# FFN up-projection start-up: early second-block weights moved to the first raw buffer, token-sum order rearranged, statistics area packed

A Trainium2 kernel in raw Bass, reviewed for correctness before it was run.

## The reference

~~~python
import math
import jax, jax.numpy as jnp
from jax import lax
import numpy as np
D_MODEL = 1024
BATCH = 1
SEQ = 1024
DEPTH = 1
HEAD_DIM = 128
ATTN_GROUPS = ((128, 1), (512, 4), (2048, 16))
N_GROUPS = 3
HEADS_PER_GROUP = 4
ATTN_QKV_W = N_GROUPS * HEADS_PER_GROUP * HEAD_DIM
ATTN_OUT = HEADS_PER_GROUP * HEAD_DIM
CONV_CH = 512
CONV_WIDTH = 31
N_MEM = 256
N_XHEADS = 4
XATTN_W = N_XHEADS * HEAD_DIM
N_BRANCH = 3
D_FF = 2816
FFN_CONV_WIDTH = 3
N_BUCKETS = 32
MAX_DISTANCE = 2048
N_REL_HEADS = N_GROUPS * HEADS_PER_GROUP
RMS_EPS = 1e-6
LN_EPS = 1e-5
N_IN = 3 * ATTN_QKV_W + 2 * CONV_CH + XATTN_W + N_BRANCH * D_MODEL
IN_SPLITS = (ATTN_QKV_W, 2 * ATTN_QKV_W, 3 * ATTN_QKV_W,
             3 * ATTN_QKV_W + CONV_CH, 3 * ATTN_QKV_W + 2 * CONV_CH,
             3 * ATTN_QKV_W + 2 * CONV_CH + XATTN_W)
kernel_name = "hybrid_gated_dilated_conformer_block"
def rms_norm(x, w, eps=RMS_EPS):
    xf = x.astype(jnp.float32)
    y = xf * lax.rsqrt(jnp.mean(xf * xf, axis=-1, keepdims=True) + eps)
    return (y * w.astype(jnp.float32)).astype(x.dtype)
def layer_norm(x, w, b, eps=LN_EPS):
    xf = x.astype(jnp.float32)
    mu = jnp.mean(xf, axis=-1, keepdims=True)
    xc = xf - mu
    y = xc * lax.rsqrt(jnp.mean(xc * xc, axis=-1, keepdims=True) + eps)
    return (y * w.astype(jnp.float32) + b.astype(jnp.float32)).astype(x.dtype)
def causal_depthwise_conv(x, w, b):
    K, C = w.shape
    y = lax.conv_general_dilated(
        x, w[:, None, :].astype(x.dtype), window_strides=(1,), padding=[(K - 1, 0)],
        dimension_numbers=("NWC", "WIO", "NWC"), feature_group_count=C)
    return y + b.astype(x.dtype)
def t5_bucket(dist):
    max_exact = N_BUCKETS // 2
    d = jnp.maximum(dist.astype(jnp.float32), 1.0)
    large = max_exact + (jnp.log(d / max_exact) / math.log(MAX_DISTANCE / max_exact)
                         * (N_BUCKETS - max_exact)).astype(jnp.int32)
    large = jnp.minimum(large, N_BUCKETS - 1)
    return jnp.where(dist < max_exact, dist, large)
def dilated_window_attention(q, k, v, bias_cols, window, dilation):
    B, S, H, Dh = q.shape
    n = window // dilation
    span = n * dilation
    s_pad = -(-S // span) * span
    nb = s_pad // span
    def to_blocks(a):
        a = jnp.pad(a, ((0, 0), (0, s_pad - S), (0, 0), (0, 0)))
        a = a.reshape(B, nb * n, dilation, H, Dh).transpose(0, 2, 1, 3, 4)
        return a.reshape(B, dilation, nb, n, H, Dh)
    def with_prev(a):
        prev = jnp.pad(a, ((0, 0), (0, 0), (1, 0), (0, 0), (0, 0), (0, 0)))[:, :, :-1]
        return jnp.concatenate([prev, a], axis=3)
    qb = to_blocks(q)
    kk = with_prev(to_blocks(k))
    vv = with_prev(to_blocks(v))
    qi = jnp.arange(n)[:, None]
    kj = jnp.arange(2 * n)[None, :]
    step = qi + n - kj
    band = (step >= 0) & (step <= n)
    not_before_start = (jnp.arange(nb)[:, None, None] > 0) | (kj[None] >= n)
    mask = band[None] & not_before_start
    bucket = t5_bucket(jnp.clip(step, 0, None) * dilation)
    bias = jnp.transpose(bias_cols[bucket].astype(jnp.float32), (2, 0, 1))
    scores = jnp.einsum("brnqhd,brnkhd->brnhqk", qb, kk).astype(jnp.float32) * (Dh ** -0.5) + bias
    scores = jnp.where(mask[:, None], scores, -jnp.inf)
    m = jnp.max(scores, axis=-1, keepdims=True)
    p = jnp.exp(scores - m)
    l = jnp.sum(p, axis=-1, keepdims=True)
    o = jnp.einsum("brnhqk,brnkhd->brnqhd", p.astype(v.dtype), vv).astype(jnp.float32)
    l_t = jnp.swapaxes(l[..., 0], 3, 4)
    lse_t = jnp.swapaxes((m + jnp.log(l))[..., 0], 3, 4)
    o = o / l_t[..., None]
    def from_blocks(a):
        a = a.reshape(B, dilation, nb * n, H, -1).transpose(0, 2, 1, 3, 4)
        return a.reshape(B, s_pad, H, -1)[:, :S]
    return from_blocks(o), from_blocks(lse_t[..., None])[..., 0]
def memory_cross_attention(zq, mem, mem_norm_w, w_mem_kv, xq_norm_w, xk_norm_w):
    B, S, _ = zq.shape
    mem_n = rms_norm(mem, mem_norm_w)
    kv = mem_n @ w_mem_kv
    mk, mv = jnp.split(kv, 2, axis=-1)
    mk = rms_norm(mk.reshape(B, -1, N_XHEADS, HEAD_DIM), xk_norm_w)
    mv = mv.reshape(B, -1, N_XHEADS, HEAD_DIM)
    q = rms_norm(zq.reshape(B, S, N_XHEADS, HEAD_DIM), xq_norm_w)
    s = jnp.einsum("bshd,bmhd->bhsm", q, mk).astype(jnp.float32) * (HEAD_DIM ** -0.5)
    p = jax.nn.softmax(s, axis=-1).astype(mv.dtype)
    o = jnp.einsum("bhsm,bmhd->bshd", p, mv)
    return o.reshape(B, S, XATTN_W)
def setup_inputs(seed: int = 0) -> dict:
    key = jax.random.key(seed)
    ks = iter(jax.random.split(key, 32))
    nrm = lambda shape, scale: scale * jax.random.normal(next(ks), shape, jnp.float32)
    L = DEPTH
    return {
        "x": nrm((BATCH, SEQ, D_MODEL), 1.0),
        "mem": nrm((BATCH, N_MEM, D_MODEL), 1.0),
        "rel_bias_table": nrm((N_BUCKETS, N_REL_HEADS), 0.2),
        "attn_norm_w": 1.0 + nrm((L, D_MODEL), 0.02),
        "w_in": nrm((L, D_MODEL, N_IN), D_MODEL ** -0.5),
        "b_gate": nrm((L, N_BRANCH * D_MODEL), 0.02),
        "q_norm_w": 1.0 + nrm((L, N_GROUPS, HEAD_DIM), 0.02),
        "k_norm_w": 1.0 + nrm((L, N_GROUPS, HEAD_DIM), 0.02),
        "w_attn_o": nrm((L, ATTN_OUT, D_MODEL), ATTN_OUT ** -0.5),
        "conv_dw_w": nrm((L, CONV_WIDTH, CONV_CH), CONV_WIDTH ** -0.5),
        "conv_dw_b": nrm((L, CONV_CH), 0.02),
        "conv_ln_w": 1.0 + nrm((L, CONV_CH), 0.02),
        "conv_ln_b": nrm((L, CONV_CH), 0.02),
        "w_conv_o": nrm((L, CONV_CH, D_MODEL), CONV_CH ** -0.5),
        "mem_norm_w": 1.0 + nrm((L, D_MODEL), 0.02),
        "w_mem_kv": nrm((L, D_MODEL, 2 * XATTN_W), D_MODEL ** -0.5),
        "xq_norm_w": 1.0 + nrm((L, HEAD_DIM), 0.02),
        "xk_norm_w": 1.0 + nrm((L, HEAD_DIM), 0.02),
        "w_cross_o": nrm((L, XATTN_W, D_MODEL), XATTN_W ** -0.5),
        "w_out": nrm((L, D_MODEL, D_MODEL), D_MODEL ** -0.5),
        "ffn_norm_w": 1.0 + nrm((L, D_MODEL), 0.02),
        "w_up": nrm((L, D_MODEL, 2 * D_FF), D_MODEL ** -0.5),
        "ffn_conv_w": nrm((L, FFN_CONV_WIDTH, 2 * D_FF), FFN_CONV_WIDTH ** -0.5),
        "ffn_conv_b": nrm((L, 2 * D_FF), 0.02),
        "w_down": nrm((L, D_FF, D_MODEL), D_FF ** -0.5),
    }
def reference(x, mem, rel_bias_table, attn_norm_w, w_in, b_gate, q_norm_w, k_norm_w, w_attn_o,
              conv_dw_w, conv_dw_b, conv_ln_w, conv_ln_b, w_conv_o, mem_norm_w, w_mem_kv,
              xq_norm_w, xk_norm_w, w_cross_o, w_out, ffn_norm_w, w_up, ffn_conv_w, ffn_conv_b,
              w_down):
    B, S, _ = x.shape
    h = x
    for l in range(DEPTH):
        xn = rms_norm(h, attn_norm_w[l])
        z = xn @ w_in[l]
        zq, zk, zv, zc_val, zc_gate, zx_q, zg = jnp.split(z, IN_SPLITS, axis=-1)
        q = rms_norm(zq.reshape(B, S, N_GROUPS, HEADS_PER_GROUP, HEAD_DIM), q_norm_w[l][:, None, :])
        k = rms_norm(zk.reshape(B, S, N_GROUPS, HEADS_PER_GROUP, HEAD_DIM), k_norm_w[l][:, None, :])
        v = zv.reshape(B, S, N_GROUPS, HEADS_PER_GROUP, HEAD_DIM)
        outs, lses = [], []
        for g, (win, dil) in enumerate(ATTN_GROUPS):
            cols = rel_bias_table[:, g * HEADS_PER_GROUP:(g + 1) * HEADS_PER_GROUP]
            o_g, lse_g = dilated_window_attention(q[:, :, g], k[:, :, g], v[:, :, g], cols, win, dil)
            outs.append(o_g)
            lses.append(lse_g)
        wts = jax.nn.softmax(jnp.stack(lses), axis=0)
        attn = jnp.sum(wts[..., None] * jnp.stack(outs), axis=0).astype(x.dtype)
        y_attn = attn.reshape(B, S, ATTN_OUT) @ w_attn_o[l]
        u = zc_val * jax.nn.sigmoid(zc_gate)
        u = causal_depthwise_conv(u, conv_dw_w[l], conv_dw_b[l])
        u = jax.nn.silu(layer_norm(u, conv_ln_w[l], conv_ln_b[l]))
        y_conv = u @ w_conv_o[l]
        y_cross = memory_cross_attention(zx_q, mem, mem_norm_w[l], w_mem_kv[l],
                                         xq_norm_w[l], xk_norm_w[l]) @ w_cross_o[l]
        gates = jax.nn.sigmoid((zg + b_gate[l]).astype(jnp.float32)).astype(x.dtype)
        gates = gates.reshape(B, S, N_BRANCH, D_MODEL)
        merged = gates[:, :, 0] * y_attn + gates[:, :, 1] * y_conv + gates[:, :, 2] * y_cross
        h = h + merged @ w_out[l]
        hn = rms_norm(h, ffn_norm_w[l])
        up = causal_depthwise_conv(hn @ w_up[l], ffn_conv_w[l], ffn_conv_b[l])
        a, gt = jnp.split(up, 2, axis=-1)
        h = h + (jax.nn.silu(gt) * a) @ w_down[l]
    return h
_drawn_inputs = setup_inputs
def setup_inputs(seed=0):
    import zlib
    import numpy as np
    out = dict(_drawn_inputs(seed))
    spreads = {}
    factors = {'rel_bias_table': 4.21,
     'attn_norm_w': 6.904,
     'b_gate': 8.0,
     'q_norm_w': 8.0,
     'k_norm_w': 8.0,
     'conv_dw_b': 22.068,
     'conv_ln_w': 33.485,
     'conv_ln_b': 35.491,
     'mem_norm_w': 8.0,
     'xq_norm_w': 8.0,
     'xk_norm_w': 8.0,
     'ffn_norm_w': 15.25,
     'ffn_conv_b': 15.006}
    for name, (base, spread) in spreads.items():
        noise = np.random.default_rng([zlib.crc32(name.encode()), seed]).standard_normal(out[name].shape)
        drawn = base * np.exp(spread * noise) if base else spread * noise
        out[name] = __import__('jax').numpy.asarray(drawn.astype(out[name].dtype))
    for name, factor in factors.items():
        out[name] = (out[name] * factor).astype(out[name].dtype)
    return out
~~~

## The kernel before

This version passed the check below.

Parts that the change does not touch are left out, as marked.

~~~python
import math
from contextlib import ExitStack
import numpy as np
import concourse.bass as bass
from concourse import mybir
F32 = mybir.dt.float32
F32R = mybir.dt.float32r
ALU = mybir.AluOpType
ACT = mybir.ActivationFunctionType
AX = mybir.AxisListType
P = 128
S = 1024
D = 1024
NT = S // P
KT = D // P
CW = 512
HD = 128
NH = 4
NG = 3
DIL = (1, 4, 16)
STEPS = 128
SPACING = (1, 4, 8)
CONV_W = 31
CONV_CH = 512
FT = CONV_CH // P
N_MEM = 256
MT = N_MEM // P
D_FF = 2816
NU = D_FF // P
N_BUCKETS = 32
MAX_DISTANCE = 2048
RMS_EPS = 1e-6
LN_EPS = 1e-5
MASKED = -1e30
RING = 8
LINE = 384
V_ATTN_NORM = 0
V_MEM_NORM = V_ATTN_NORM + KT
V_FFN_NORM = V_MEM_NORM + KT
V_GATE_B = V_FFN_NORM + KT
V_QNORM = V_GATE_B + 3 * KT
V_KNORM = V_QNORM + NG
V_XQ = V_KNORM + NG
V_XK = V_XQ + 1
V_DW_B = V_XK + 1
V_LN_W = V_DW_B + FT
V_LN_B = V_LN_W + FT
ROWS_A = V_LN_B + FT
V_FB = ROWS_A
V_FW = V_FB + 2 * NU
V_DW = V_FW + 3 * 2 * NU
NV = V_DW + FT * CONV_W
assert ROWS_A + 2 * NU <= P and NV <= CW
V_QS = NV
NVECS = NV + NG + 1
SLOTS_GROUP = 3 * RING
BASE_MEM = 0
BASE_ATT = BASE_MEM + 2 * RING
BASE_GLU = BASE_ATT + NG * SLOTS_GROUP
BASE_CROSS = BASE_GLU + 2 * RING
SLOTS_BRANCH = 3 * RING
BASE_BRANCH = BASE_CROSS + RING
BASE_WOUT = BASE_BRANCH + 3 * SLOTS_BRANCH
BASE_UP = BASE_WOUT + 2 * RING
BASE_DOWN = BASE_UP
COL_Q, COL_K, COL_V = 0, NG * CW, 2 * NG * CW
COL_VAL = 3 * NG * CW
COL_GLU = COL_VAL + CONV_CH
COL_XQ = COL_GLU + CONV_CH
COL_GATE = COL_XQ + CW
def bias_constants():
    onehot = np.zeros((N_BUCKETS + 1, NG * LINE), np.float32)
    exact = N_BUCKETS // 2
    for g in range(NG):
        for i in range(LINE):
# ... lines 76 to 79 left out
            else:
                large = exact + int(np.float32(math.log(max(d, 1) / exact) / math.log(MAX_DISTANCE / exact)
                                               * (N_BUCKETS - exact)))
                row = d if d < exact else min(large, N_BUCKETS - 1)
            onehot[row, g * LINE + i] = 1.0
    return onehot
def build(nc, x, mem, rel_bias_table, attn_norm_w, w_in, b_gate, q_norm_w, k_norm_w, w_attn_o, conv_dw_w,
# ... lines 87 to 93 left out
    with ctx:
# ... lines 95 to 99 left out
        whi = at("whi", RING * slot_bytes, [RING, CW], F32R)
        wlo = at("wlo", 2 * RING * slot_bytes, [RING, CW], F32R)
        ACTS = 3 * RING * slot_bytes
        act_hi = at("act_hi", ACTS, [KT, S], F32R)
        act_lo = at("act_lo", ACTS + KT * S * 4, [KT, S], F32R)
        SMALL = ACTS + 2 * KT * S * 4
        ident = at("ident", SMALL, [P])
        mirror_sb = at("mirror_sb", SMALL + 512, [P])
        vecs = at("vecs", SMALL + 1024, [NVECS])
        STATS = SMALL + 1024 + (NVECS * 4 + 63) // 64 * 64
        sumsq = at("sumsq", STATS, [NT])
        meansq = at("meansq", STATS + 32, [NT])
        rstd = at("rstd", STATS + 64, [2, NT])
        minus_half = at("minus_half", STATS + 128, [NT])
        softstat = at("softstat", STATS + 160, [4, 2, NH])
        recip_l = at("recip_l", STATS + 288, [2, NH])
        moments = at("moments", STATS + 320, [2, 8])
        ln_sums = at("ln_sums", STATS + 384, [6])
        row_sumsq = at("row_sumsq", STATS + 416, [NT + MT])
        row_meansq = at("row_meansq", STATS + 480, [NT + MT])
        row_scale = at("row_scale", STATS + 544, [NT + MT])
        FREE = (STATS + 544 + 64 + P - 1) // P * P
        psum = ctx.enter_context(nc.psum_tensor("psum", [P, 8, CW], F32))
        def banks(b, n=2):
            return psum[:, b:b + n, :].rearrange("p b c -> p (b c)")
        bias_lines = nc.dram_tensor("bias_lines", (NG, NH, LINE), F32).ap()
        group_out = [nc.dram_tensor(f"group_out{g}", (S, NH * HD + 2 * NH), F32).ap() for g in range(NG)]
        h_dram = nc.dram_tensor("h_scratch", (S, D), F32).ap()
        def sem(name):
            return ctx.enter_context(nc.semaphore(name))
        w_loaded = [sem(f"w_loaded{p}") for p in range(RING)]
# ... lines 131 to 133 left out
        def load_slot(sp, turn, pos, src):
            if not (isinstance(turn, int) and turn == 0):
                sp.wait_ge(w_lo[pos % 2], 4 * (turn - 1) + pos // 2 + 1)
            sp.dma_start(stage[:, pos, :], src).then_inc(w_loaded[pos], 16)
        def split_hi(act, turn, pos):
            act.wait_ge(w_loaded[pos], 16 * (turn + 1))
            if not (isinstance(turn, int) and turn == 0):
                act.wait_ge(w_freed, RING * (turn - 1) + pos + 1)
            nc.scalar.copy(whi[:, pos, :], stage[:, pos, :]).then_inc(w_hi, 1)
# ... lines 143 to 176 left out
        def three(pe, dst, lhs, rhs, first, last):
            nc.tensor.matmul(dst, lhs[1], rhs[0], start=first, stop=False, skip_group_check=True)
            nc.tensor.matmul(dst, lhs[0], rhs[1], start=False, stop=False, skip_group_check=True)
            return nc.tensor.matmul(dst, lhs[0], rhs[0], start=False, stop=last, skip_group_check=True)
# ... lines 181 to 237 left out
        def rows_act_squares(act, r, which, ready):
            for t in which:
                ready(act, t)
                if r.tile0 + t >= 1:
                    act.wait_ge(row_ss, r.tile0 + t)
                nc.scalar.activation(r.junk[:], r.rows[:, t, :], ACT.Square,
                                     accum_out=row_sumsq[:, r.stat + t:r.stat + t + 1]).then_inc(row_ss, 1)
        def rows_pool(pool, r, b):
            s = slice(r.stat + b * r.batch, r.stat + (b + 1) * r.batch)
            pool.wait_ge(row_ss, r.tile0 + (b + 1) * r.batch)
            nc.gpsimd.tensor_scalar(row_meansq[:, s], row_sumsq[:, s], 1.0 / D, RMS_EPS, ALU.mult,
                                    ALU.add).then_inc(row_ms, 1)
# ... lines 250 to 296 left out
        MEM_KV = [("mk_hi", [NH, N_MEM]), ("mk_lo", [NH, N_MEM]), ("mv_hi", [MT, CW]), ("mv_lo", [MT, CW])]
        new_kv = [at("new_" + name, FREE + 74752 + i * 4096, shape, F32R) for i, (name, shape) in enumerate(MEM_KV)]
        kv_dram = [nc.dram_tensor(name, [P] + shape, F32).ap() for name, shape in MEM_KV]
# ... lines 300 to 412 left out
        def memory_stage():
# ... lines 414 to 429 left out
            def scalar(act):
                rows_act_squares(act, mr, range(MT), lambda e, t: e.wait_ge(mem_loaded, 16))
                act.wait_ge(vecs_ready, 1)
                for k in range(KT):
# ... lines 434 to 491 left out
            def tensor(pe):
                pe.wait_ge(ident_loaded, 16)
                pe.wait_ge(row_scaled, MT)
                for k in range(4):
                    rows_pe_bank(pe, mr, 0, k)
# ... lines 497 to 504 left out
                def bias_line(g):
# ... lines 506 to 510 left out
                    nc.tensor.matmul(psum[0:NH, 3, 0:LINE], table_aug[0:N_BUCKETS + 1, g * NH:(g + 1) * NH],
                                     onehot_sb[0:N_BUCKETS + 1, g * LINE:(g + 1) * LINE],
                                     start=True, stop=True).then_inc(lines_mm, 1)
                def mem_when_cut(k):
                    pe.wait_ge(row_lo, mr.bank0 + k + 1)
# ... lines 516 to 521 left out
                def between_values(t, k):
                    if k == (1, 5)[t]:
                        norm_pe(pe, t, t, mem_qn)
                    if (k >= 4) == (t == 0):
                        pe.wait_ge(row_scaled, xr.tile0 + NT // 2)
                        rows_pe_bank(pe, xr, 0, (k + 4) % KT)
                token_gemm(pe, MT, 1, mem_tiles[0], True, False, lambda k: between_values(0, k))
# ... lines 529 to 551 left out
        X_ROWS = FREE + 65536 + FT * (S + 32) * 4 + 2 * S * 4
# ... lines 553 to 575 left out
        N_TILES = len(tiles)
        assert tiles[NT - 1].index == 2 * MT + NT - 1
        A_Q = NG * NT
        A_ALL = A_Q + NT
        GROUP_TILES = range(0, N_TILES - NT)
        CROSS_TILES = range(N_TILES - NT, N_TILES)
# ... lines 582 to 625 left out
        act_pair = (act_hi, act_lo)
        def gate_features(pe, before, slots, step=None, start=0):
            for f in range(start, 4):
                n = before + f
# ... lines 630 to 643 left out
        PAD = CONV_W - 1
# ... lines 645 to 656 left out
        HEAD = 7
        REST = CONV_W - HEAD
# ... lines 659 to 661 left out
        N_CONV = len(conv_list)
        assert sorted(conv_list) == sorted(sum(conv_taps, []))
        conv_sum = [acc[:], acc_odd[:], acc[:], acc_odd[:]]
        def conv_step(dve, n):
# ... lines 666 to 677 left out
            else:
                step = nc.vector.scalar_tensor_tensor(u[:, f, 0:S] if tap == 0 else total, src, w, total,
                                                      ALU.mult, ALU.add)
            step.then_inc(conv_done, 1)
        conv_steps = iter(range(N_CONV))
        def conv(dve, count):
            for _, n in zip(range(count), conv_steps):
                conv_step(dve, n)
        def tiles_pe(pe, part, filler):
            first, end = part[0], part[-1] + 1
            for i in range(first, end + 4):
                if i < end:
# ... lines 690 to 695 left out
                    if 2 <= i <= 3:
                        pe.wait_ge(row_scaled, xr.tile0 + NT)
                        between = lambda k: None if k % 2 else rows_pe_bank(pe, xr, 1, (i - 2) * 4 + k // 2)
                    token_gemm(pe, tl.index, tl.turn, tl.lhs, tl.t == 0, tl.last, between)
# ... lines 700 to 851 left out
        def tiles_dve(dve, part, free_time):
            first, end = part[0], part[-1] + 1
            for i in range(first, end + 4):
# ... lines 855 to 877 left out
                if tl:
# ... lines 879 to 891 left out
                    nc.vector.tensor_reduce(softstat[:, tl.a % 4, 1, :], src, AX.X, ALU.max,
                                            negate=True).then_inc(m_done, 1)
                tl = tile_of(part, i, "KQX")
                if tl:
# ... lines 896 to 915 left out
        def attention_stage():
            def sync(sp):
                sp.wait_ge(hn_lo, MT)
                sp.wait_ge(gemm_freed, 2 * MT)
                for src, dst in zip(new_kv, kv_dram):
                    sp.dma_start(dst, src[:].bitcast(F32)).then_inc(kv_stored, 16)
# ... lines 922 to 1031 left out
        LN_STEPS = [5 + 11 * q // 2 for q in range(NT)]
# ... lines 1033 to 1176 left out
        PREP_STEPS = NT + 2
        SIGMOID_AFTER = (2, 5, 7)
        NOTHING = (lambda e, q: None,) * 4
        prepare = [NOTHING, (channels_norm_pe, channels_norm_act, channels_norm_dve, channels_norm_pool),
                   (groups_mean_pe, groups_mean_act, groups_mean_dve, lambda e, q: None)]
        POOL_SUMS = (4, 5, 6)
# ... lines 1183 to 1194 left out
        CONV_GATES = (14, 32)
        CONV_VALUES = 3
# ... lines 1197 to 1318 left out
        H_BATCH = 2
        HB = H_BATCH * P
# ... lines 1321 to 1323 left out
        turn_o = BASE_WOUT // RING
        io = 2 * MT + N_TILES
        hr = Rows(xr, h_rows, banks(4), NT, H_BATCH, V_FFN_NORM, act_hi, act_lo)
        T_DOWN = BASE_DOWN // RING
        HALF_K = KT // 2
        xt = [at(f"xt{b}", FREE + off, [KT, HB]) for b, off in enumerate((86016, 0, 8192, 16384))]
        T_BYTES = HALF_K * CW * 4
        t2, t3, t4 = ([at(f"t{n}_{part}", (2 * i + j) * T_BYTES, [HALF_K, CW], F32R)
                       for j, part in enumerate(("hi", "lo"))] for i, n in enumerate((2, 3, 4)))
        t1_raw = at("t1_raw", ACTS + KT * S * 4, [KT, S])
        K1, K2 = slice(0, HALF_K), slice(HALF_K, KT)
        N1, N2 = slice(0, CW), slice(CW, S)
        b11, t1, b21, b22 = ([act_hi[:, k, n], act_lo[:, k, n]] for k, n in ((K1, N1), (K1, N2), (K2, N1), (K2, N2)))
        moving = {1: b11, 2: b21, 3: b22, 4: t4, 5: t1, 6: t2, 7: t3}
        U_W = FREE + 32768
        u_raw = [at(f"u_raw{par}", U_W + par * 8192, [2, KT, P]) for par in range(2)]
        u_hi = at("u_hi", U_W + 16384, [7, HALF_K, P], F32R)
        u_lo = at("u_lo", U_W + 16384 + 14336, [7, HALF_K, P], F32R)
        u_sums = at("u_sums", U_W + 45056, [4, HALF_K, P])
        u_next = [at("u_next_hi", U_W + 45056, [2, HALF_K, P], F32R),
                  at("u_next_lo", U_W + 45056 + 4096, [2, HALF_K, P], F32R)]
        yg = at("yg", FREE, [S])
        yv = at("yv", FREE + 4096, [S])
        g_buf = [at(f"g_buf{par}", FREE + 8192 + par * 4096, [S]) for par in range(2)]
        value = at("value", FREE + 16384, [S])
        s1, q1, q2 = (at(name, FREE + 24576 + i * 2048, [CW]) for i, name in enumerate(("s1", "q1", "q2")))
        gated_dram = nc.dram_tensor("gated_scratch", (NU * P, S), F32).ap()
        BANK_A, BANK_B, BANK_E = (0, 4), (1, 5), (2, 3)
        H_LAST_BANKS = (2, 3, 6, 7)
        h_last = [sem("h_last_act"), sem("h_last_dve")]
        h_raw = sem("h_raw")
        t_sum = sem("t_sum")
        t_hi = sem("t_hi")
        t_lo = sem("t_lo")
        up_p = {i: sem(f"up_p{i}") for i in range(1, 8)}
        up_hi = {i: sem(f"up_hi{i}") for i in range(1, 8)}
        up_lo = {i: sem(f"up_lo{i}") for i in range(1, 8)}
# ... lines 1361 to 1388 left out
        def h_act_raw(act, b):
            for k in range(KT):
                act.wait_ge(row_tr, hr.bank0 + b * KT + k + 1)
                nc.scalar.activation(xt[b][:, k, :], psum[:, (2, 3, 6, 7)[k % 4], 0:HB], ACT.Copy,
                                     scale=vecs[:, V_FFN_NORM + k:V_FFN_NORM + k + 1]).then_inc(h_raw, 1)
        def h_last_act(act, k):
            act.wait_ge(row_tr, hr.bank0 + 3 * KT + (k | 1) + 1)
            nc.scalar.activation(xt[3][:, k, :], psum[:, H_LAST_BANKS[k // 2], k % 2 * HB:(k % 2 + 1) * HB], ACT.Copy,
                                 scale=vecs[:, V_FFN_NORM + k:V_FFN_NORM + k + 1]).then_inc(h_last[0], 1)
        def h_last_dve(dve, k):
            dve.wait_ge(row_tr, hr.bank0 + 3 * KT + (k | 1) + 1)
            nc.vector.tensor_scalar(xt[3][:, k, :], psum[:, H_LAST_BANKS[k // 2], k % 2 * HB:(k % 2 + 1) * HB],
                                    vecs[:, V_FFN_NORM + k:V_FFN_NORM + k + 1], None, ALU.mult).then_inc(h_last[1], 1)
# ... lines 1402 to 1408 left out
        H_PARTS = [(0, K1), (0, K2), (1, K1), (1, K2), (2, K2), (3, K2)]
        def h_act_hi(act, which):
            for n in which:
# ... lines 1412 to 1414 left out
                else:
                    for part in h_last:
                        act.wait_ge(part, HALF_K)
                nc.scalar.copy(act_hi[:, k, h_cols(b)], xt[b][:, k, :]).then_inc(row_hi, 1)
        def h_dve_lo(dve, which):
            for n in which:
                b, k = H_PARTS[n]
                dve.wait_ge(row_hi, hr.bank0 + n + 1)
                nc.vector.tensor_tensor(act_lo[:, k, h_cols(b)], xt[b][:, k, :], act_hi[:, k, h_cols(b)].bitcast(F32),
                                        ALU.subtract).then_inc(row_lo, 1)
        def t_cols(q):
            return slice(q * HB, (q + 1) * HB)
        def t_raw(i, q):
            if i == 1:
                return t1_raw[:, K1, CW + q * HB:CW + (q + 1) * HB]
            return {2: xt[q][:, K1, :], 3: xt[q + 2][:, K1, :], 4: xt[q][:, K2, :]}[i]
        def t_half(i, part, q):
            return moving[{1: 5, 2: 6, 3: 7, 4: 4}[i]][part][:, :, t_cols(q)]
        T_SUMS = [(i, q) for q in range(2) for i in (1, 2, 3, 4)]
        T_HALVES = [(2, 0), (3, 0), (1, 0), (4, 0), (2, 1), (3, 1), (1, 1), (4, 1)]
        def t_dve_sum(dve, i, q):
            near, far = xt[q], xt[q + 2]
            if i == 1:
                if q == 0:
                    dve.wait_ge(h_raw, 3 * KT)
                else:
                    for part in h_last:
                        dve.wait_ge(part, HALF_K)
                a, b = far[:, K1, :], near[:, K1, :]
            elif i == 2:
                dve.wait_ge(t_sum, T_SUMS.index((1, q)) + 1)
                a, b = far[:, K2, :], t_raw(1, q)
            elif i == 3:
                a, b = far[:, K2, :], far[:, K1, :]
            else:
                dve.wait_ge(t_sum, T_SUMS.index((2, q)) + 1)
                a, b = xt[q][:, K2, :], t_raw(2, q)
            nc.vector.tensor_tensor(t_raw(i, q), a, b, ALU.subtract).then_inc(t_sum, 1)
        def t_act_hi(act, which):
            for i, q in which:
                act.wait_ge(t_sum, T_SUMS.index((i, q)) + 1)
                if i in (3, 4):
                    act.wait_ge(w_freed, BASE_DOWN)
                nc.scalar.copy(t_half(i, 0, q), t_raw(i, q)).then_inc(t_hi, 1)
        def t_dve_lo(dve, which):
            for i, q in which:
                dve.wait_ge(t_hi, T_HALVES.index((i, q)) + 1)
                nc.vector.tensor_tensor(t_half(i, 1, q), t_raw(i, q), t_half(i, 0, q).bitcast(F32),
                                        ALU.subtract).then_inc(t_lo, 1)
        def up_param(base, kind, U):
            col = base + kind * NU + U
            return vecs[:, bass.ds(col, 1)]
        up_cols = w_up.rearrange("(k p) (h c) -> p h k c", p=P, h=2)
        def up_load(sp, U, par):
            if not (isinstance(U, int) and U < 2):
                sp.wait_ge(up_lo[4], U - 1)
            for kind in range(2):
                sp.dma_start(u_raw[par][:, kind], up_cols[:, kind, :, bass.ds(U * P, P)]).then_inc(raw_loaded[par], 16)
        S_OF = {5: 0, 6: 1, 7: 2, 3: 3}
        def up_block(par, i):
            kind, k = {1: (1, K1), 2: (1, K2), 4: (0, K2)}[i]
            return u_raw[par][:, kind, k, :]
        def up_source(par, i):
            return u_sums[:, S_OF[i]] if i in S_OF else up_block(par, i)
        def up_slot(i, part, ahead=False):
            return u_next[part][:, i - 1] if ahead else (u_hi, u_lo)[part][:, i - 1]
        def up_act_hi(act, U, half_U, par, i, ahead=False):
            first = isinstance(U, int) and U == 0
            if i in S_OF:
                act.wait_ge(up_sum, 4 * U + S_OF[i] + 1)
            else:
                act.wait_ge(raw_loaded[par], 32 * half_U + 32)
            if ahead:
                for n in S_OF:
                    act.wait_ge(up_lo[n], 1)
            elif not first:
                act.wait_ge(up_p[i], U)
            nc.scalar.copy(up_slot(i, 0, ahead), up_source(par, i)).then_inc(up_hi[i], 1)
        def up_dve_lo(dve, U, par, i, ahead=False):
            dve.wait_ge(up_hi[i], U + 1)
            nc.vector.tensor_tensor(up_slot(i, 1, ahead), up_source(par, i), up_slot(i, 0, ahead).bitcast(F32),
                                    ALU.subtract).then_inc(up_lo[i], 1)
        def up_dve_sum(dve, U, half_U, par, s):
            value_low = u_raw[par][:, 0, K1, :]
            if not (isinstance(U, int) and U == 0):
                dve.wait_ge(up_lo[(5, 6, 7, 3)[s]], U)
                if s < 2:
                    dve.wait_ge(up_sum, 4 * U + (-2 if s == 0 else 0))
            if s == 0:
                dve.wait_ge(raw_loaded[par], 32 * half_U + 32)
                if isinstance(U, int) and U == 1:
                    dve.wait_ge(up_p[1], 2)
                    dve.wait_ge(up_p[2], 2)
                ins = nc.vector.tensor_tensor(u_sums[:, 0], value_low, up_block(par, 4), ALU.add)
            elif s == 1:
                dve.wait_ge(up_sum, 4 * U + 1)
                ins = nc.vector.tensor_tensor(u_sums[:, 1], u_sums[:, 0], up_block(par, 1), ALU.subtract)
            elif s == 2:
                ins = nc.vector.tensor_tensor(u_sums[:, 2], up_block(par, 1), value_low, ALU.subtract)
            else:
                dve.wait_ge(up_sum, 4 * U + 2)
                ins = nc.vector.tensor_tensor(u_sums[:, 3], up_block(par, 2), u_sums[:, 1], ALU.subtract)
            ins.then_inc(up_sum, 1)
        def up_s1(act, U, par):
            first = isinstance(U, int) and U == 0
            act.wait_ge(up_p[1], U + 1)
            if not first:
                act.wait_ge(c11_done, U)
            nc.scalar.copy(s1[:], psum[:, BANK_A[par], :]).then_inc(s1_done, 1)
        def up_q1(act, U, par):
            first = isinstance(U, int) and U == 0
            act.wait_ge(up_p[6], U + 1)
            if not first:
                act.wait_ge(c21_done, U)
            nc.scalar.copy(q1[:], psum[:, BANK_A[par], :]).then_inc(q1_done, 1)
        def up_q2(act, U, par):
            first = isinstance(U, int) and U == 0
            act.wait_ge(up_p[5], U + 1)
            if not first:
                act.wait_ge(c22_done, U)
            nc.scalar.copy(q2[:], psum[:, BANK_A[par], :]).then_inc(q2_done, 1)
        def up_c12(act, U, par):
            act.wait_ge(up_p[3], U + 1)
            nc.scalar.copy(yg[:, N2], psum[:, BANK_A[par], :]).then_inc(c12_done, 1)
        def up_c11(dve, U, par):
            dve.wait_ge(up_p[2], U + 1)
            dve.wait_ge(s1_done, U + 1)
            if not (isinstance(U, int) and U == 0):
                dve.wait_ge(tap_g, 2 * U)
            nc.vector.tensor_tensor(yg[:, N1], psum[:, BANK_B[par], :], s1[:], ALU.add).then_inc(c11_done, 1)
        def up_c22(dve, U, par):
            dve.wait_ge(up_p[7], U + 1)
            dve.wait_ge(q2_done, U + 1)
            if not (isinstance(U, int) and U == 0):
                dve.wait_ge(tap_v, 2 * U)
            nc.vector.tensor_tensor(yv[:, N2], psum[:, BANK_E[par], :], q2[:], ALU.add).then_inc(c22_done, 1)
        def up_c21(dve, U, par):
            dve.wait_ge(up_p[4], U + 1)
            nc.vector.tensor_tensor(yv[:, N1], psum[:, BANK_E[par], :], q1[:], ALU.add).then_inc(c21_done, 1)
        def up_base(act, kind, U, half_U, par):
            if kind:
                act.wait_ge(c11_done, U + 1)
                act.wait_ge(c12_done, U + 1)
                if not (isinstance(U, int) and U < 2):
                    act.wait_ge(gated_stored[par], 16 * half_U)
            else:
                act.wait_ge(c21_done, U + 1)
                if not (isinstance(U, int) and U == 0):
                    act.wait_ge(gated_done, U)
            met(act)
# ... lines 1565 to 1588 left out
        def up_mul(pe, U, par, i, ahead=False, between=None):
            pe.wait_ge(up_lo[i], U + 1)
            bank = (BANK_B if i == 2 else BANK_E if i in (7, 4) else BANK_A)[par]
            for k in range(HALF_K):
                mm = three(pe, psum[:, bank, :], [up_slot(i, part, ahead)[:, k, :] for part in range(2)],
                           [half[:, k, :] for half in moving[i]], k == 0 and i in (1, 2, 7), k == HALF_K - 1)
                if k == HALF_K - 1:
                    mm.then_inc(up_p[i], 1)
                if between:
                    between(k)
        def up_pe_1(pe, U, par, ahead=False, between=None):
            if not (isinstance(U, int) and U < 2):
                pe.wait_ge(c12_done, U - 1)
# ... lines 1602 to 1622 left out
        def w_out_stage():
# ... lines 1624 to 1634 left out
            def tensor(pe):
                pe.wait_ge(sig_done, 4 + 3 * KT)
                for j in range(2):
                    for t in range(NT):
# ... lines 1639 to 1646 left out
                        if j == 1 and t in (4, 5):
                            b = t - 4
                            pe.wait_ge(row_scaled, hr.tile0 + (b + 1) * H_BATCH)
                            between = lambda k: h_pe_bank(pe, b, k)
                        if j == 1 and t == 7:
                            def between(k):
                                if k == 0:
                                    pe.wait_ge(row_scaled, hr.tile0 + 3 * H_BATCH)
                                h_pe_bank(pe, 2, k)
                        token_gemm(pe, io + j * NT + t, turn_o + j, lhs, t == 0, t == NT - 1, between)
            def scalar(act):
# ... lines 1658 to 1660 left out
                for i in (1, 2):
                    up_act_hi(act, 1, 0, 1, i, True)
                for t in range(NT):
                    if t in (4, 5):
# ... lines 1665 to 1668 left out
                    act.dma_start(h_dram[t * P:(t + 1) * P, :], h_rows[:, t, :]).then_inc(h_stored[t // H_BATCH], 16)
                    rows_act_squares(act, hr, [t], lambda e, t: None)
                    if t in (4, 5):
                        h_act_hi(act, range(2 * t - 8, 2 * t - 6))
                t_act_hi(act, T_HALVES[0:1])
                h_act_hi(act, [4])
            def gpsimd(pool):
                for b in h_batches:
                    rows_pool(pool, hr, b)
            def vector(dve):
                def scale(b):
                    dve.wait_ge(h_stored[b], 16 * H_BATCH)
                    rows_dve_scale(dve, hr, b)
                def first_pairs(step):
                    if step in (2, 3):
                        for s in (0, 1) if step == 2 else (2, 3):
                            up_dve_sum(dve, 0, 0, 0, s)
                    elif step in (4, 5, 6, 7):
                        for i in ((1, 2), (6, 7), (5, 3), (4,))[step - 4]:
                            up_dve_lo(dve, 0, 0, i)
                    elif step in (NT, NT + 1):
                        up_dve_lo(dve, 1, 1, step - NT + 1, True)
                for j in range(2):
                    for t in range(NT):
                        if t == NT - 1 and j == 0:
                            splits_dve(dve, turn_o + 1)
                        n = io + j * NT + t
                        cols = slice(j * CW, (j + 1) * CW)
                        wait_gemm(dve, n)
                        if t % H_BATCH == 0:
                            dve.wait_ge(res_loaded[j][t // H_BATCH], 16)
                        nc.vector.tensor_tensor(h_rows[:, t, cols], psum[:, n % 2, :], h_rows[:, t, cols],
                                                ALU.add).then_inc(gemm_freed, 1)
                        first_pairs(NT * j + t)
                        if j == 1 and t in (4, 5):
                            h_dve_lo(dve, range(2 * t - 8, 2 * t - 6))
                        if j == 1 and t in (2, 3, 5):
                            scale((2, 3, 5).index(t))
                t_dve_sum(dve, 1, 0)
                t_dve_sum(dve, 2, 0)
                scale(3)
                t_dve_sum(dve, 3, 0)
                t_dve_sum(dve, 4, 0)
            return sync, tensor, scalar, gpsimd, vector
        FIRST_K = 8
        gated = at("gated", FREE, [NU, S])
        d_stage = at("d_stage", 0, [2, CW])
        d_hi = at("d_hi", 2 * slot_bytes, [2, CW], F32R)
        d_lo = at("d_lo", 4 * slot_bytes, [2, CW], F32R)
        gs = [[at(f"gs_{part}{pos}", (6 + 4 * i + 2 * pos) * slot_bytes, [S], F32R) for pos in range(2)]
              for i, part in enumerate(("hi", "lo"))]
        h_res = at("h_res", ACTS + S * 4, [NT, D])
# ... lines 1721 to 1727 left out
        N_LATE = NU - FIRST_K
# ... lines 1729 to 1736 left out
        def first_split(act, pos):
            act.wait_ge(up_p[7], NU)
            act.wait_ge(gated_loaded[pos], 16)
            nc.scalar.copy(gs[0][pos][:], gated[:, FIRST_K + pos, :]).then_inc(gs_hi_done, 1)
# ... lines 1741 to 1749 left out
        def up_stage():
            LAST = NU - 1
# ... lines 1752 to 1760 left out
            def middle(pe, U, par):
                up_pe_6(pe, U, par)
                up_pe_7(pe, U, par)
                up_pe_5(pe, U, par)
                up_pe_1(pe, U + 1, 1 - par)
                up_pe_3(pe, U, par)
                up_pe_4(pe, U, par)
                up_pe_2(pe, U + 1, 1 - par)
            def tensor(pe):
                pe.wait_ge(gemm_freed, io + 2 * NT - 1)
                pe.wait_ge(row_lo, hr.bank0 + 3)
                up_pe_1(pe, 0, 0)
                pe.wait_ge(gemm_freed, io + 2 * NT)
                pe.wait_ge(row_lo, hr.bank0 + 4)
                up_pe_2(pe, 0, 0)
                pe.wait_ge(row_ss, hr.tile0 + NT)
                up_pe_1(pe, 1, 1, True)
                pe.wait_ge(row_scaled, hr.tile0 + NT)
                pe.wait_ge(h_raw, 3 * KT)
                for k in range(KT):
                    h_last_pe(pe, k)
                up_pe_2(pe, 1, 1, True)
                pe.wait_ge(t_lo, T_HALVES.index((2, 1)) + 1)
                up_pe_6(pe, 0, 0)
                pe.wait_ge(t_lo, T_HALVES.index((3, 1)) + 1)
                up_pe_7(pe, 0, 0)
                pe.wait_ge(t_lo, T_HALVES.index((1, 1)) + 1)
                up_pe_5(pe, 0, 0)
                pe.wait_ge(row_lo, hr.bank0 + 6)
                up_pe_3(pe, 0, 0)
                pe.wait_ge(t_lo, T_HALVES.index((4, 1)) + 1)
                up_pe_4(pe, 0, 0)
                for U in (1, 2):
                    middle(pe, U, U % 2)
                with pe.Fori(1, NU // 2 - 1) as cc:
                    for i in range(2):
                        middle(pe, 2 * cc + (1 + i), 1 - i)
                up_pe_6(pe, LAST, 1)
                up_pe_7(pe, LAST, 1)
                up_pe_5(pe, LAST, 1)
                up_pe_3(pe, LAST, 1)
                up_pe_4(pe, LAST, 1)
            def pair_act(act, U, half_U, half_next, par):
                np = 1 - par
                start = isinstance(U, int) and U == 0
                last = isinstance(U, int) and U == LAST
                if not start:
                    up_act_hi(act, U, half_U, par, 3)
# ... lines 1809 to 1821 left out
                    up_act_hi(act, U + 1, half_next, np, 5)
                    up_s1(act, U + 1, np)
                else:
                    for pos in range(2):
                        first_split(act, pos)
                up_c12(act, U, par)
                up_base(act, 1, U, half_U, par)
                up_base(act, 0, U, half_U, par)
            def scalar(act):
                t_act_hi(act, T_HALVES[1:4])
                for k in (0, 1, 4, 5):
                    h_last_act(act, k)
                up_s1(act, 0, 0)
                t_act_hi(act, T_HALVES[4:7])
                h_act_hi(act, [5])
                t_act_hi(act, T_HALVES[7:8])
                for U in range(3):
                    pair_act(act, U, U // 2, (U + 1) // 2, U % 2)
                with act.Fori(1, NU // 2 - 1) as cc:
                    for i in range(2):
                        pair_act(act, 2 * cc + (1 + i), cc + i, cc + 1, 1 - i)
                pair_act(act, LAST, LAST // 2, None, 1)
                up_silu(act, LAST, 1)
            def gpsimd(pool):
                pass
            def pair_dve(dve, U, half_next, par):
                np = 1 - par
                start = isinstance(U, int) and U == 0
                last = isinstance(U, int) and U == LAST
                up_c11(dve, U, par)
                if not last:
                    for n in range(3):
                        up_dve_sum(dve, U + 1, half_next, np, n)
                if not start:
                    up_dve_lo(dve, U, par, 3)
                if not last:
                    up_dve_sum(dve, U + 1, half_next, np, 3)
                if not start:
                    up_dve_lo(dve, U, par, 4)
                    if not last:
                        up_dve_lo(dve, U + 1, np, 1)
                    up_taps(dve, 0, U - 1, np)
                    up_product(dve, U - 1, np)
                if not last:
                    up_dve_lo(dve, U + 1, np, 6)
# ... lines 1867 to 1869 left out
                    if not start:
                        up_dve_lo(dve, U + 1, np, 2)
                    up_dve_lo(dve, U + 1, np, 5)
                else:
                    for pos in range(2):
                        down_lows(dve, 0, pos, FIRST_K + pos)
                up_taps(dve, 1, U, par)
                up_c21(dve, U, par)
            def vector(dve):
                t_dve_lo(dve, T_HALVES[0:1])
                h_dve_lo(dve, [4])
                t_dve_lo(dve, T_HALVES[1:4])
                for k in (2, 3, 6, 7):
                    h_last_dve(dve, k)
                t_dve_sum(dve, 1, 1)
                t_dve_sum(dve, 2, 1)
                t_dve_lo(dve, T_HALVES[4:5])
                t_dve_sum(dve, 3, 1)
                t_dve_lo(dve, T_HALVES[5:7])
                h_dve_lo(dve, [5])
                t_dve_sum(dve, 4, 1)
                t_dve_lo(dve, T_HALVES[7:8])
                for U in range(3):
                    pair_dve(dve, U, (U + 1) // 2, U % 2)
                with dve.Fori(1, NU // 2 - 1) as cc:
                    for i in range(2):
                        pair_dve(dve, 2 * cc + (1 + i), cc + 1, 1 - i)
                pair_dve(dve, LAST, None, 1)
                up_taps(dve, 0, LAST, 1)
                up_product(dve, LAST, 1)
            return sync, tensor, scalar, gpsimd, vector
        def down_stage():
            def piece_k(i):
                return i + FIRST_K if i < N_LATE else i - N_LATE
            def sync(sp):
# ... lines 1905 to 1921 left out
                for i in range(2):
                    load_gated(i)
                sp.wait_ge(up_p[6], NU)
                for pos in range(2):
                    load_piece(0, pos, piece_k(pos), 0, True)
                sp.wait_ge(up_p[4], NU)
                for i in range(2, NU):
                    if i == 4:
# ... lines 1930 to 2043 left out
_INS = ["x", "mem", "rel_bias_table", "attn_norm_w", "w_in", "b_gate", "q_norm_w", "k_norm_w", "w_attn_o",
        "conv_dw_w", "conv_dw_b", "conv_ln_w", "conv_ln_b", "w_conv_o", "mem_norm_w", "w_mem_kv", "xq_norm_w",
        "xk_norm_w", "w_cross_o", "w_out", "ffn_norm_w", "w_up", "ffn_conv_w", "ffn_conv_b", "w_down"]
def kernel(**inputs):
# ... lines 2048 to 2057 left out
    for name, a in arrays.items():
        args[name] = nc.dram_tensor("in_" + name, a.shape, _mybir.dt.from_np(a.dtype), kind="ExternalInput").ap()
    result = nc.dram_tensor("out_0", (1, S, D), _mybir.dt.float32, kind="ExternalOutput").ap()
# ... lines 2061 to 2064 left out
~~~

## The change

The change lets the second hidden block's weight sums run during the output projection. It does this by moving the ahead-of-time hi/lo weights of products 1 and 2 out of the `u_sums` area and into the consumed `u_raw[0]` buffer. The token-side sums and hi/lo splits are reordered so that the T2, T3 and T1 operands come first and T4 last, with a separate `T_LOWS` list for the order of the low parts. The last transposed batch moves ahead of product 1 of block 1 on the tensor engine. The row statistics are packed into one tensor, and the shared free area starts at a 512-byte boundary.

~~~diff
--- before.py
+++ after.py
@@ -105,21 +105,20 @@
         SMALL = ACTS + 2 * KT * S * 4
         ident = at("ident", SMALL, [P])
         mirror_sb = at("mirror_sb", SMALL + 512, [P])
         vecs = at("vecs", SMALL + 1024, [NVECS])
-        STATS = SMALL + 1024 + (NVECS * 4 + 63) // 64 * 64
+        STATS = SMALL + 1024 + (NVECS * 4 + 31) // 32 * 32
         sumsq = at("sumsq", STATS, [NT])
         meansq = at("meansq", STATS + 32, [NT])
         rstd = at("rstd", STATS + 64, [2, NT])
         minus_half = at("minus_half", STATS + 128, [NT])
         softstat = at("softstat", STATS + 160, [4, 2, NH])
         recip_l = at("recip_l", STATS + 288, [2, NH])
         moments = at("moments", STATS + 320, [2, 8])
         ln_sums = at("ln_sums", STATS + 384, [6])
-        row_sumsq = at("row_sumsq", STATS + 416, [NT + MT])
-        row_meansq = at("row_meansq", STATS + 480, [NT + MT])
-        row_scale = at("row_scale", STATS + 544, [NT + MT])
-        FREE = (STATS + 544 + 64 + P - 1) // P * P
+        row_stats = at("row_stats", STATS + 416, [3, NT + MT])
+        row_sumsq, row_meansq, row_scale = (row_stats[:, i, :] for i in range(3))
+        FREE = (STATS + 536 + 511) // 512 * 512
         psum = ctx.enter_context(nc.psum_tensor("psum", [P, 8, CW], F32))
         def banks(b, n=2):
             return psum[:, b:b + n, :].rearrange("p b c -> p (b c)")
         bias_lines = nc.dram_tensor("bias_lines", (NG, NH, LINE), F32).ap()
@@ -1339,10 +1338,9 @@
         u_raw = [at(f"u_raw{par}", U_W + par * 8192, [2, KT, P]) for par in range(2)]
         u_hi = at("u_hi", U_W + 16384, [7, HALF_K, P], F32R)
         u_lo = at("u_lo", U_W + 16384 + 14336, [7, HALF_K, P], F32R)
         u_sums = at("u_sums", U_W + 45056, [4, HALF_K, P])
-        u_next = [at("u_next_hi", U_W + 45056, [2, HALF_K, P], F32R),
-                  at("u_next_lo", U_W + 45056 + 4096, [2, HALF_K, P], F32R)]
+        u_next = [at("u_next_hi", U_W, [2, HALF_K, P], F32R), at("u_next_lo", U_W + 4096, [2, HALF_K, P], F32R)]
         yg = at("yg", FREE, [S])
         yv = at("yv", FREE + 4096, [S])
         g_buf = [at(f"g_buf{par}", FREE + 8192 + par * 4096, [S]) for par in range(2)]
         value = at("value", FREE + 16384, [S])
@@ -1429,10 +1427,11 @@
                 return t1_raw[:, K1, CW + q * HB:CW + (q + 1) * HB]
             return {2: xt[q][:, K1, :], 3: xt[q + 2][:, K1, :], 4: xt[q][:, K2, :]}[i]
         def t_half(i, part, q):
             return moving[{1: 5, 2: 6, 3: 7, 4: 4}[i]][part][:, :, t_cols(q)]
-        T_SUMS = [(i, q) for q in range(2) for i in (1, 2, 3, 4)]
-        T_HALVES = [(2, 0), (3, 0), (1, 0), (4, 0), (2, 1), (3, 1), (1, 1), (4, 1)]
+        T_SUMS = [(1, 0), (2, 0), (3, 0), (1, 1), (2, 1), (3, 1), (4, 0), (4, 1)]
+        T_HALVES = [(2, 0), (3, 0), (1, 0), (2, 1), (3, 1), (1, 1), (4, 0), (4, 1)]
+        T_LOWS = [(2, 0), (3, 0), (2, 1), (3, 1), (1, 0), (1, 1), (4, 0), (4, 1)]
         def t_dve_sum(dve, i, q):
             near, far = xt[q], xt[q + 2]
             if i == 1:
                 if q == 0:
@@ -1467,8 +1466,11 @@
         up_cols = w_up.rearrange("(k p) (h c) -> p h k c", p=P, h=2)
         def up_load(sp, U, par):
             if not (isinstance(U, int) and U < 2):
                 sp.wait_ge(up_lo[4], U - 1)
+            if isinstance(U, int) and U == 2:
+                for i in (1, 2):
+                    sp.wait_ge(up_p[i], 2)
             for kind in range(2):
                 sp.dma_start(u_raw[par][:, kind], up_cols[:, kind, :, bass.ds(U * P, P)]).then_inc(raw_loaded[par], 16)
         S_OF = {5: 0, 6: 1, 7: 2, 3: 3}
         def up_block(par, i):
@@ -1484,9 +1486,9 @@
                 act.wait_ge(up_sum, 4 * U + S_OF[i] + 1)
             else:
                 act.wait_ge(raw_loaded[par], 32 * half_U + 32)
             if ahead:
-                for n in S_OF:
+                for n in range(1, 8):
                     act.wait_ge(up_lo[n], 1)
             elif not first:
                 act.wait_ge(up_p[i], U)
             nc.scalar.copy(up_slot(i, 0, ahead), up_source(par, i)).then_inc(up_hi[i], 1)
@@ -1501,11 +1503,8 @@
                 if s < 2:
                     dve.wait_ge(up_sum, 4 * U + (-2 if s == 0 else 0))
             if s == 0:
                 dve.wait_ge(raw_loaded[par], 32 * half_U + 32)
-                if isinstance(U, int) and U == 1:
-                    dve.wait_ge(up_p[1], 2)
-                    dve.wait_ge(up_p[2], 2)
                 ins = nc.vector.tensor_tensor(u_sums[:, 0], value_low, up_block(par, 4), ALU.add)
             elif s == 1:
                 dve.wait_ge(up_sum, 4 * U + 1)
                 ins = nc.vector.tensor_tensor(u_sums[:, 1], u_sums[:, 0], up_block(par, 1), ALU.subtract)
@@ -1687,8 +1686,10 @@
                         for i in ((1, 2), (6, 7), (5, 3), (4,))[step - 4]:
                             up_dve_lo(dve, 0, 0, i)
                     elif step in (NT, NT + 1):
                         up_dve_lo(dve, 1, 1, step - NT + 1, True)
+                        for s in (0, 1) if step == NT else (2, 3):
+                            up_dve_sum(dve, 1, 0, 1, s)
                 for j in range(2):
                     for t in range(NT):
                         if t == NT - 1 and j == 0:
                             splits_dve(dve, turn_o + 1)
@@ -1707,9 +1708,8 @@
                 t_dve_sum(dve, 1, 0)
                 t_dve_sum(dve, 2, 0)
                 scale(3)
                 t_dve_sum(dve, 3, 0)
-                t_dve_sum(dve, 4, 0)
             return sync, tensor, scalar, gpsimd, vector
         FIRST_K = 8
         gated = at("gated", FREE, [NU, S])
         d_stage = at("d_stage", 0, [2, CW])
@@ -1772,24 +1772,24 @@
                 up_pe_1(pe, 0, 0)
                 pe.wait_ge(gemm_freed, io + 2 * NT)
                 pe.wait_ge(row_lo, hr.bank0 + 4)
                 up_pe_2(pe, 0, 0)
-                pe.wait_ge(row_ss, hr.tile0 + NT)
-                up_pe_1(pe, 1, 1, True)
                 pe.wait_ge(row_scaled, hr.tile0 + NT)
                 pe.wait_ge(h_raw, 3 * KT)
                 for k in range(KT):
                     h_last_pe(pe, k)
+                pe.wait_ge(row_ss, hr.tile0 + NT)
+                up_pe_1(pe, 1, 1, True)
                 up_pe_2(pe, 1, 1, True)
-                pe.wait_ge(t_lo, T_HALVES.index((2, 1)) + 1)
+                pe.wait_ge(t_lo, T_LOWS.index((2, 1)) + 1)
                 up_pe_6(pe, 0, 0)
-                pe.wait_ge(t_lo, T_HALVES.index((3, 1)) + 1)
+                pe.wait_ge(t_lo, T_LOWS.index((3, 1)) + 1)
                 up_pe_7(pe, 0, 0)
-                pe.wait_ge(t_lo, T_HALVES.index((1, 1)) + 1)
+                pe.wait_ge(t_lo, T_LOWS.index((1, 1)) + 1)
                 up_pe_5(pe, 0, 0)
                 pe.wait_ge(row_lo, hr.bank0 + 6)
                 up_pe_3(pe, 0, 0)
-                pe.wait_ge(t_lo, T_HALVES.index((4, 1)) + 1)
+                pe.wait_ge(t_lo, T_LOWS.index((4, 1)) + 1)
                 up_pe_4(pe, 0, 0)
                 for U in (1, 2):
                     middle(pe, U, U % 2)
                 with pe.Fori(1, NU // 2 - 1) as cc:
@@ -1827,15 +1827,15 @@
                 up_c12(act, U, par)
                 up_base(act, 1, U, half_U, par)
                 up_base(act, 0, U, half_U, par)
             def scalar(act):
-                t_act_hi(act, T_HALVES[1:4])
                 for k in (0, 1, 4, 5):
                     h_last_act(act, k)
+                t_act_hi(act, T_HALVES[1:3])
                 up_s1(act, 0, 0)
-                t_act_hi(act, T_HALVES[4:7])
+                t_act_hi(act, T_HALVES[3:6])
                 h_act_hi(act, [5])
-                t_act_hi(act, T_HALVES[7:8])
+                t_act_hi(act, T_HALVES[6:8])
                 for U in range(3):
                     pair_act(act, U, U // 2, (U + 1) // 2, U % 2)
                 with act.Fori(1, NU // 2 - 1) as cc:
                     for i in range(2):
@@ -1848,14 +1848,14 @@
                 np = 1 - par
                 start = isinstance(U, int) and U == 0
                 last = isinstance(U, int) and U == LAST
                 up_c11(dve, U, par)
-                if not last:
+                if not last and not start:
                     for n in range(3):
                         up_dve_sum(dve, U + 1, half_next, np, n)
                 if not start:
                     up_dve_lo(dve, U, par, 3)
-                if not last:
+                if not last and not start:
                     up_dve_sum(dve, U + 1, half_next, np, 3)
                 if not start:
                     up_dve_lo(dve, U, par, 4)
                     if not last:
@@ -1875,21 +1875,22 @@
                         down_lows(dve, 0, pos, FIRST_K + pos)
                 up_taps(dve, 1, U, par)
                 up_c21(dve, U, par)
             def vector(dve):
-                t_dve_lo(dve, T_HALVES[0:1])
-                h_dve_lo(dve, [4])
-                t_dve_lo(dve, T_HALVES[1:4])
                 for k in (2, 3, 6, 7):
                     h_last_dve(dve, k)
                 t_dve_sum(dve, 1, 1)
                 t_dve_sum(dve, 2, 1)
-                t_dve_lo(dve, T_HALVES[4:5])
+                t_dve_lo(dve, T_HALVES[0:1])
                 t_dve_sum(dve, 3, 1)
-                t_dve_lo(dve, T_HALVES[5:7])
-                h_dve_lo(dve, [5])
+                t_dve_lo(dve, T_HALVES[1:2])
+                t_dve_lo(dve, T_HALVES[3:5])
+                t_dve_lo(dve, T_HALVES[2:3])
+                t_dve_lo(dve, T_HALVES[5:6])
+                h_dve_lo(dve, [4, 5])
+                t_dve_sum(dve, 4, 0)
                 t_dve_sum(dve, 4, 1)
-                t_dve_lo(dve, T_HALVES[7:8])
+                t_dve_lo(dve, T_HALVES[6:8])
                 for U in range(3):
                     pair_dve(dve, U, (U + 1) // 2, U % 2)
                 with dve.Fori(1, NU // 2 - 1) as cc:
                     for i in range(2):
~~~

## The check

The check is the build for the chip, then a run in the instruction-level simulator with its race detector on. The run must end, and the outputs must be finite and agree with the reference within bounds. The ways it can end:

A. it passes
B. a data race: two accesses to the same memory (SBUF, PSUM or DRAM) that nothing orders, a PSUM bank conflict among them
C. a semaphore race: a wait that different increments can meet, or an increment or clear that is not ordered with a wait and can change what the wait sees
D. deadlock or hang: instructions wait on each other for ever, whether the build finds the cycle, the simulator stops, or the run times out
E. NaN or inf turns up in an output or on the way
F. wrong values: finite, but they differ from the reference by more than the check allows
G. a read of memory that was never written or still holds another tile's data, or an access out of bounds
H. the build refuses the kernel: no space, an operand or instruction that the hardware rules do not allow, or a check of the builder such as low-precision accumulation
I. the chip stops the program with an error

## The review, before the run

**`u_next` over `u_raw[0]`.** Each half is 2·4·128·4 = 4096 bytes, so the pair covers exactly the 8192 bytes of `u_raw[0]`.
- The block-0 readers are the ACT hi copies, the DVE lows of 1, 2 and 4, and the four sums.
- ACT now waits `for n in range(1, 8): act.wait_ge(up_lo[n], 1)`. The lows of 5, 6, 7 and 3 imply the sums, and every low implies its hi copy.
- The DVE writes of `u_next_lo` follow `up_hi[i]` ≥ 2, so they inherit that order.
- The next writer is the block-2 load. It waits `up_lo[4]` ≥ 1 and, new, `sp.wait_ge(up_p[i], 2)` for i = 1 and 2, which is the end of the PE reads.

This guard holds only if block 2 is loaded with a Python int. That call is not shown. The other engines' loops start at block 3, which suggests that it is.

**Deadlock from the new waits.** `up_lo[4]` reaches 1 at DVE step 7. ACT must already have issued block 0's hi copies and the second weight split by then, or the old kernel could not have reached the second column half. `up_p[2]` = 2 needs no later SP transfer: the residual loads precede it, and ACT issues the h stores itself.

**Early block-1 sums.** `up_dve_sum(dve, 1, 0, 1, s)` waits `raw_loaded[1]` ≥ 32, `up_lo` ≥ 1 for the matching product, and `up_sum` ≥ 2, 4, 5 and 6 where required. `u_sums` no longer shares memory with `u_next`, so dropping the `up_p` waits is sound. `pair_dve(0)` skips these sums through `not start`, so `up_sum` goes 4, 8, then 12 in `pair_dve(1)`, with no duplicate.

**T order.**
- DVE sums run (1,0),(2,0),(3,0) in the output stage, then (1,1),(2,1),(3,1),(4,0),(4,1). This equals `T_SUMS`.
- ACT slices 0:1, 1:3, 3:6 and 6:8 follow `T_HALVES`.
- DVE lows run (2,0),(3,0),(2,1),(3,1),(1,0),(1,1),(4,0),(4,1). This equals `T_LOWS`.
- PE waits on `t_lo` become 3, 4, 6 and 8. Each covers both token halves of its operand.
- DVE low waits on `t_hi` are 1, 2, 4, 5, 3, 6, 7, 8. Each is reachable without a cycle.

**In-place buffers.**
- T2 overwrites near K1 after `h_dve_lo` 0 and 2 and after T1, by its `t_sum` wait of 1 or 4.
- T3 overwrites far K1 after T1 completes. T4 overwrites near K2 after `h_dve_lo` 1 and 3.
- T1's low overwrites `t1_raw`. ACT has by then passed `t_sum` ≥ 2 or 5, so the T2 sum has read it.

**Delayed T4 against the `yg` alias.** `xt[1]` K1 shares bytes with `yg`, and `up_c12` writes `yg[:, N2]`. The token-side count that PE waits for just before product 3 is `row_lo`, and that wait does not protect the read in sum (4,1). ACT does: `t_act_hi(act, T_HALVES[6:8])` waits `t_sum` ≥ 8 before `pair_act(0)`. `yv`, `g_buf` and `value` are written after `c11`, which follows every DVE low. Safe.

**PSUM.**
- The last transposes use banks 2, 3, 6 and 7 after `h_raw` ≥ 24.
- Block 1's product 1 writes bank 4, and `pe.wait_ge(row_ss, hr.tile0 + NT)` moved with it.
- Bank 2 is reused by product 7 after `t_lo` ≥ 4, which implies both `h_last` counts reached 4.
- ACT and DVE read `h_last` from disjoint banks.

**Layout.** With 2048-byte slots, `SMALL` is 114688. `NVECS` is 372, so `vecs` ends at 117200 and `STATS` is 117216. `row_stats` spans 117632 to 117752, and `FREE` is 117760 (230·512), below the old 117888. Nothing overlaps. Slicing an access pattern again is already done with `moving`.

**Numerics.** The same operations and operands are used; only their order in time changes.

The least trusted place is the unseen block-2 load call, which decides whether the new guard is live and where SP blocks.

A 86%, B 6%, C 1%, D 3%, E 0.5%, F 1.5%, G 0.5%, H 1%, I 0.5%

Forecast: A

## The result

The version failed with a data race.

~~~text
RaceCondition: Single-core race (core 0)
WRITE(yv_148) without proper synchronization with prior op READ(xt1_130) which is DVE instruction #908, but this WRITE is only synchronized with DVE instructions through #906.
Prior Instruction I-13576 : DVE TensorTensor wait:S[t_hi]>=8 out=[dt.float32r@t4_lo_138_set+256:[[2048, 128], [512, 4], [1, 256]]] in=[dt.float32@xt1_130_set+1024:[[2048, 128], [1, 1024]], dt.float32@t4_hi_137_set+256:[[2048, 128], [512, 4], [1, 256]]] op=AluOpType.subtract  update:S[t_lo]++1
Current Instruction I-13586 : DVE TensorTensor wait:S[q2_done]>=1 out=[dt.float32@yv_148_set+512:[[1024, 128], [1, 512]]] in=[dt.float32@psum_set+1024:[[4096, 128], [1, 512]], dt.float32@q2_154_set:[[512, 128], [1, 512]]] op=AluOpType.add  update:S[c22_done]++1
~~~

## The repair

A later version passed the same check. Against the failing version:

~~~diff
--- before.py
+++ after.py
@@ -1884,18 +1884,19 @@
                 t_dve_sum(dve, 3, 1)
                 t_dve_lo(dve, T_HALVES[1:2])
                 t_dve_lo(dve, T_HALVES[3:5])
                 t_dve_lo(dve, T_HALVES[2:3])
                 t_dve_lo(dve, T_HALVES[5:6])
                 h_dve_lo(dve, [4, 5])
                 t_dve_sum(dve, 4, 0)
                 t_dve_sum(dve, 4, 1)
                 t_dve_lo(dve, T_HALVES[6:8])
+                dve.wait_ge(t_lo, len(T_LOWS))
                 for U in range(3):
                     pair_dve(dve, U, (U + 1) // 2, U % 2)
                 with dve.Fori(1, NU // 2 - 1) as cc:
                     for i in range(2):
                         pair_dve(dve, 2 * cc + (1 + i), cc + 1, 1 - i)
                 pair_dve(dve, LAST, None, 1)
                 up_taps(dve, 0, LAST, 1)
                 up_product(dve, LAST, 1)
             return sync, tensor, scalar, gpsimd, vector
~~~

## Why

The two accesses share bytes. `xt[1]` starts at `FREE + 0` and holds 8·256 floats, 8192 bytes. `yv = at("yv", FREE + 4096, [S])` therefore covers exactly its K2 half. T4's sum is in place: `t_raw(4, 1)` is `xt[1][:, K2, :]`, elements 1024 to 2047, which is the message's `xt1_130_set+1024`. `up_c22` writes `yv[:, N2]`, which is elements 1536 to 2047 of `xt[1]`, the tiles k = 6 and 7.

The reader is the low of (4, 1), the last instruction of `t_dve_lo(dve, T_HALVES[6:8])`. The writer is `up_c22` for U = 0. Both run on DVE, and the detector does not take program order there as proof that the earlier instruction has finished. It needs a wait that the completion of the low must precede.

For U = 0, `up_c22` waits `up_p[7]` ≥ 1 and `q2_done` ≥ 1.
- Product 7 waits `t_lo` ≥ 4.
- `up_q2` waits `up_p[5]` ≥ 1, and product 5 waits `t_lo` ≥ 6.
- The low of (4, 1) is the eighth in `T_LOWS`. The wait for 8 stands just before `up_pe_4(pe, 0, 0)`, and of the two `yv` writers shown only `up_c21` waits for that product.

The best proof DVE has is the low's own `t_hi` ≥ 8, which ACT raises after `t_sum` ≥ 8, the sum (4, 1). In DVE order come sum (4, 1), low (4, 0), low (4, 1). With the last as #908, the sum is #906, which matches "only synchronized with DVE instructions through #906".

The older version also ended its prologue with this low, and its product 5 waited `t_lo` ≥ 7, which does not cover the eighth either. What ordered it was incidental. `pair_dve(0)` then ran the block-1 sums after the low. Sum 1 waits `up_sum` ≥ 5, which only sum 0 could provide, and sum 3 waits for 6. Meeting such a wait proved that DVE had completed an instruction issued after the low. The change moved these sums into `first_pairs` and skips them with `if not last and not start:`. `up_sum` now reaches 8 in the output stage, so no wait on it for 8 or less says anything about the later low. The low for product 6 of block 1, which waits on `up_hi[6]`, lost the same indirect proof, because that hi copy waits `up_sum` ≥ 6.

The repair adds one line, `dve.wait_ge(t_lo, len(T_LOWS))`, before the first `pair_dve`. In the code shown only `t_dve_lo` increments `t_lo`, eight times in all, so a count of 8 means that the low of (4, 1) has completed. All eight lows stand earlier in DVE order and none waits on `pair_dve`, so no cycle arises. This is a real ordering edge between the reader and the writer, not a silencing of the check.

The repair leaves the other edits as they were, so the packed statistics, the moved `u_next`, the block-2 load guard and the new T order did not need to change. The deferred T4 did not create this pair: its second low was already last. Whether a wait placed only in `up_c22` for U = 0 would also suffice is not run.

## On a chip

The evidence does not show harm on a chip. The VectorE skill page measures stale data for a same-engine read after a write, removed by a semaphore or one intervening DVE op; this is a write after a read with at least `up_c11` between, a case that the page does not report. The confirmed objection is the checker's, and the kernel relied on an ordering that no wait supplied.

## The review in hindsight

The step that failed is "`yv`, `g_buf` and `value` are written after `c11`, which follows every DVE low. Safe." It took program order on DVE as completion, though the kernel itself puts a wait between dependent DVE steps, for example `dve.wait_ge(up_sum, 4 * U + 1)`. The review had found that `xt[1]` K1 lies under `yg`, but did not spell out that 4096 bytes further `yv` lies over K2, the operand of the very last low.

Chasing the waits of `up_c22` gives `t_lo` ≥ 4 through product 7 and ≥ 6 through product 5, against 8 needed. The review had listed those counts, 3, 4, 6 and 8, and did not set them against the writers of `yv`.

The review also checked the skipped sums only for their count ("`up_sum` goes 4, 8, then 12") and not for the ordering that the old sums gave to whatever followed them in `pair_dve(0)`. Letter B was given 6%. The place named as least trusted, the block-2 load call, played no part.

## What to carry to other kernels

When instructions with waits are moved out of a stretch of code, ask which later writes had been relying on those waits, and check that each reused buffer still has an edge of its own. Two DVE instructions are not ordered by position alone for this race detector, so name the semaphore count that the earlier one's completion must precede. For each buffer laid over another, compare the count its first writer can prove with the index of the last reader: here 6 against 8.
